# A change to a kernel

A Trainium2 kernel in raw Bass. Each change is traced through the code before it is run; then its result is given, and at the end why.

## The inputs

From the reference program:

~~~python
D_MODEL = 1024
BATCH = 1
SEQ = 1024
DEPTH = 1
CHUNK = 64
N_MIXERS = 3
N_HEADS = 16
HEAD_DIM = D_MODEL // N_HEADS
Q_BLOCK = 128
SG_CHUNK = 128
SG_WIDTH = D_MODEL
SG_GROUPS = 8
SG_GROUP_DIM = SG_WIDTH // SG_GROUPS
CONV_WIDTH = 31
D_FF = 4 * D_MODEL
N_A = (DEPTH + 2) // N_MIXERS
N_B = (DEPTH + 1) // N_MIXERS
N_C = DEPTH // N_MIXERS
EPS = 1e-6
D_MIX = D_MODEL
D_POOL = D_MIX // 4
POOL_WINDOWS = (2, 4, 8, 16)
N_POOL_GROUPS = len(POOL_WINDOWS)
POOL_GROUP = D_POOL // N_POOL_GROUPS
D_RWKV = D_MIX - D_POOL
HEAD_SIZE = 64
N_RWKV_HEADS = D_RWKV // HEAD_SIZE
D_DECAY_LORA = 64
D_AAA_LORA = 64
D_GATE_LORA = 128
D_RWKV_IN = 3 * D_RWKV + D_DECAY_LORA + D_AAA_LORA + D_GATE_LORA
D_IN = D_POOL + D_RWKV_IN
N_GROUPS = 4
EXPERTS_PER_GROUP = 8
N_EXPERTS = N_GROUPS * EXPERTS_PER_GROUP
TOP_K = 2
D_EXPERT = D_MODEL // 4
ROW_BLOCK = 128
LN_EPS = 1e-5
LNX_EPS = 64e-5
DEEPNORM_ALPHA = (2.0 * DEPTH) ** 0.25
DEEPNORM_BETA = (8.0 * DEPTH) ** -0.25
def setup_inputs(seed=0):
    out = dict(first_inputs(seed))
    for name, value in second_inputs(seed + 1).items():
        if name != "x":
            out[name + "_2"] = value
    return out
def setup_inputs(seed=0):
    import zlib
    import numpy as np
    out = dict(_drawn_inputs(seed))
    spreads = {}
    factors = {'norm_mix': 4.219,
     'fox_q_norm': 5.695,
     'fox_k_norm': 6.257,
     'a0_2': 4.622,
     'k_k_2': 23.644,
     'k_a_2': 3.193,
     'lnx_b_2': 28.92,
     'ln1_b_2': 3.768,
     'router_group_b_2': 4.998,
     'router_expert_b_2': 7.635,
     'ln2_b_2': 5.52,
     'w_up_2': 4.148,
     'lnx_g_2': 3.401}
    for name, (base, spread) in spreads.items():
        noise = np.random.default_rng([zlib.crc32(name.encode()), seed]).standard_normal(out[name].shape)
        drawn = base * np.exp(spread * noise) if base else spread * noise
        out[name] = __import__('jax').numpy.asarray(drawn.astype(out[name].dtype))
    for name, factor in factors.items():
        out[name] = (out[name] * factor).astype(out[name].dtype)
    return out
~~~

## The kernel

This version passes the check below. Parts that the changes do not touch are left out, as marked.

~~~python
from contextlib import ExitStack
import concourse.bass as bass
from concourse import mybir
F32 = mybir.dt.float32
BF16 = mybir.dt.bfloat16
I32 = mybir.dt.int32
U32 = mybir.dt.uint32
ALU = mybir.AluOpType
ACT = mybir.ActivationFunctionType
AX = mybir.AxisListType
P = 128
S = 1024
D = 1024
TT = S // P
KT = D // P
NB = 512
# ... lines 17 to 32 left out
    def ps(self, name, shape, dt=F32):
        return self.stack.enter_context(self.nc.psum_tensor(f"{self.tag}_{name}", shape, dt))
    def sem(self, name):
        handle = self.stack.enter_context(self.nc.semaphore(f"{self.tag}_{name}"))
        USED.append(handle)
        return handle
# ... lines 39 to 99 left out
def stage_norm_qkv(nc, x, cols1, w_ada, w_f, b_f, w_qkv, qk_gain, main, xres, modc, cols, silu, hT, wf, fb, ss, f_rows, gates, norm, gain, ident):
# ... lines 101 to 113 left out
    with Scope(nc, "qkv") as s:
        sums = xres
        wq = s.sb("wq", [P, 2, KT, QN])
        small = s.sb("small", [P, 2, HN])
        ps = s.ps("ps", [P, 8, NB])
# ... lines 119 to 145 left out
        tokens, columns = s.sem("tokens"), s.sem("columns")
# ... lines 147 to 160 left out
        with nc.Block() as block:
# ... lines 162 to 273 left out
            def _(act):
# ... lines 275 to 282 left out
                def first(c, i):
# ... lines 284 to 287 left out
                    nc.scalar.copy(first_copy, ps[:, bank_of[c, i, "m1"], 0:HN]).then_inc(taken, 1)
# ... lines 289 to 314 left out
                for r in range(0, 2 * KT, 2):
                    act.wait_ge(turned, r + 1)
                    nc.scalar.copy(hT[:, r % KT, (r // KT) * NB:(r // KT + 1) * NB], ps[:, r % TB, :]).then_inc(taken_a, 1)
                act.wait_ge(mm_mod, 1)
                nc.scalar.copy(mod_rows, ps[:, mod_bank, :]).then_inc(rows_taken, 1)
# ... lines 320 to 326 left out
                nc.scalar.copy(fparts, ps[:, 6:8, :].rearrange("p a b -> p (a b)")).then_inc(f_copied, 1)
# ... lines 328 to 515 left out
        self.at = {}
    def add(self, *key):
        self.at[key] = len(self.at)
# ... lines 519 to 537 left out
def stage_attention(nc, x, xres, qkv, norm, gain, tail, f_rows, w_ada, w_o, silu, ada_acc, ident):
    first = attention_turns()
    with Scope(nc, "att") as s:
# ... lines 541 to 574 left out
        with nc.Block() as block:
# ... lines 576 to 761 left out
            def _(act):
                def take_qk(p, r):
# ... lines 764 to 766 left out
                    if r < 2:
                        nc.scalar.copy(dst, src).then_inc(left[0], 1)
                    else:
                        nc.scalar.activation(dst, src, ACT.Identity, scale=gain[:, 2:3]).then_inc(left[0], 1)
                def take_p(g, c):
# ... lines 772 to 775 left out
                    nc.scalar.copy(probT[g % 2][:, 0, c * NB:c * NB + w], turn[:, 0, 0:w]).then_inc(left[0], 1)
# ... lines 777 to 879 left out
def stage_out_mlp(nc, main, tail, early, w1, w2, w_head, xres, ada_acc, b_ada, cols, modc, gates, ones, ident):
# ... lines 881 to 885 left out
    with Scope(nc, "mlp") as s:
# ... lines 887 to 891 left out
        ps = s.ps("ps", [P, 8, NB])
# ... lines 893 to 899 left out
        sums = [w2s[:, n, :, :].rearrange("p a (b c) -> p (a b) c", c=NB) for n in range(2)]
# ... lines 901 to 987 left out
        with nc.Block() as block:
# ... lines 989 to 1031 left out
            def _(pe):
# ... lines 1033 to 1037 left out
                def out_product(q, name):
# ... lines 1039 to 1046 left out
                    rows, cols_of = {"m1": (main[:, t1, 0:NB], WO11), "m2": (main[:, t1, NB:D], WO21), "m5": (OS1, OT1),
# ... lines 1048 to 1115 left out
                def down_product(g, j, name):
# ... lines 1117 to 1121 left out
                    T, S = down_sum[j % 2][0:3], down_sum[j % 2][3]
# ... lines 1123 to 1187 left out
            def _(act):
# ... lines 1189 to 1210 left out
                def out_first(q):
# ... lines 1212 to 1214 left out
                    nc.scalar.copy(out_copy[q % 2], ps[:, out_bank(q, "m1"), :]).then_inc(out_taken, 1)
# ... lines 1216 to 1231 left out
                for half in range(2):
                    for j in range(FPAIRS):
# ... lines 1234 to 1237 left out
                        nc.scalar.copy(first_copy, ps[:, bank(n, "m1"), 0:QB]).then_inc(taken, 1)
# ... lines 1239 to 1243 left out
                    for g in range(2 * half, 2 * half + 2):
                        if g == 2:
                            for c in range(KT):
                                act.wait_ge(x_turned, c + 1)
                                nc.scalar.copy(hT[:, c, NB:2 * NB], ps[:, 7, :]).then_inc(x_taken, 1)
                        for i in range(7):
                            act.wait_ge(whole, 7 * g + i + 1)
                            nc.scalar.copy(copies[g][:, i, :], ps[:, i, :]).then_inc(copied, 1)
                act.wait_ge(copied, 7 * PASSES)
            @block.vector
            def _(dve):
                def sums_of(n):
                    A11, A12, A21, A22 = (w1s[:, n % 2, k0:k0 + HK, f * P:(f + 1) * P]
                                          for f, k0 in ((0, 0), (0, HK), (1, 0), (1, HK)))
                    S = [sums[n % 2][:, i, :].rearrange("p (k f) -> p k f", k=HK) for i in range(4)]
# ... lines 1259 to 1309 left out
                def down_sums(g, j, i, x):
                    at = FPAIRS * g + j
                    T, S = down_sum[j % 2][0:3], down_sum[j % 2][3]
# ... lines 1313 to 1463 left out
PAIRS = 6
HS = 64
NPAR = 10
MU_R, MU_K, MU_V, W0, A0, K_K, K_A, R_K, LNX_G, LNX_B = range(NPAR)
WIN = 64
WPAIRS = S // P // 2
LEVELS = 6
LN_EPS = 1e-5
LNX_EPS = 64e-5
ALPHA = 2.0 ** 0.25
# ... lines 1474 to 1476 left out
        self.sem, self.names = sem, names.split()
    def at(self, i, name):
        return i * len(self.names) + self.names.index(name) + 1
class Early:
    def __init__(self, scope, par_all):
# ... lines 1482 to 1484 left out
        self.gains = scope.sb("gains", [P, PAIRS * P])
# ... lines 1486 to 1488 left out
def stage_pool(nc, main, tail, early, head_cols, pool_w, inv_count, lora_in, gate, xres, y_dram, ident, pre, A):
# ... lines 1490 to 1492 left out
    with Scope(nc, "pool") as s:
# ... lines 1494 to 1497 left out
        ps = s.ps("ps", [P, 8, NB])
# ... lines 1499 to 1511 left out
        with nc.Block() as block:
# ... lines 1513 to 1566 left out
            def _(act):
                def take(half, n):
                    act.wait_ge(mm, place(half, n) + 1)
                    nc.scalar.copy(z[:, n, PAD + half * NB:PAD + (half + 1) * NB], ps[:, place(half, n), :]).then_inc(copied, 1)
# ... lines 1571 to 1577 left out
                for c in range(KT):
                    act.wait_ge(x_turned, c + 1)
                    nc.scalar.copy(xT[:, c, 0:NB], ps[:, 4 + c % 4, :]).then_inc(x_taken, 1)
# ... lines 1581 to 1585 left out
                nc.scalar.activation(lora_in[0:HS, 0, :], lora_in[0:HS, 0, :], ACT.Tanh).then_inc(bent, 1)
# ... lines 1587 to 1595 left out
            def _(dve):
# ... lines 1597 to 1608 left out
                def pool_sums(half, n):
# ... lines 1610 to 1612 left out
                    for level in range(2 + 2 * n):
                        lo = start + (2 * lag - 1) * half
                        last = level == 1 + 2 * n
                        if last:
                            done(nc.vector.tensor_tensor(dst[HS:P, lo:hi], src[HS:P, lo:hi], src[HS:P, lo - lag:hi - lag], ALU.add))
                            done(nc.vector.tensor_copy(dst[0:HS, lo:hi], src[0:HS, lo:hi]))
# ... lines 1619 to 1643 left out
def stage_rwkv(nc, ps, main, tail, early, pre, w_rkv, lora_up, ln_rows, lora_in, w_mix, ident):
    UT = 2 * P
    UNITS = PAIRS * WPAIRS
# ... lines 1647 to 1650 left out
    with Scope(nc, "rwkv") as s:
        ws, up, par_all, gains, cst, head_of, keep = pre.ws, pre.up, pre.par_all, pre.gains, pre.cst, pre.head_of, pre.keep
        xT, mixT = main[:, :, 2 * D:3 * D], main[:, :, 0:D]
        halves = tail[:, 768:768 + UNITS * NPAR]
# ... lines 1655 to 1682 left out
        ZT = s.sb("ZT", [P, NW, HS])
        ST = s.sb("ST", [P, NW, HS])
        STF = s.sb("STF", [P, HS])
        Y = s.sb("Y", [P, 2, 2, HS])
        YN = s.sb("YN", [P, 2, 2, HS])
        BV = s.sb("BV", [P, 2, 2, HS])
        stats = s.sb("stats", [P, 4, 6])
        mv = s.sb("mv", [P, 4, 2])
        rstd = s.sb("rstd", [P, 3, 4])
        def mixed(u):
            n = min(u, UNITS - 1)
            return mixT[:, 2 + n // WPAIRS, n % WPAIRS * UT:(n % WPAIRS + 1) * UT]
        w_in = [s.sem("w_in_r"), s.sem("w_in_k"), s.sem("w_in_v")]
        mixed_first, rows_in = s.sem("mixed_first"), s.sem("rows_in")
        up_in, cleared, zeroed, mix_in = s.sem("up_in"), s.sem("cleared"), s.sem("zeroed"), s.sem("mix_in")
        pe_l = Steps(s.sem("pe_lora"), "wa")
        pe_a = Steps(s.sem("pe_make"), "g k kk_sum r v gram")
        act_a = Steps(s.sem("act_make"), "w a k k_part g ag ep en ex fac kk_sq kk r r_part v v_part")
        dve_a = Steps(s.sem("dve_make"), "lw scan lm lx ends fac ends_on k sq_max n2 k_a "
                      "r_z sakk A v_z B K r R v carry fac_in")
        pe_w = Steps(s.sem("pe_win"), "turn ak_v x1 t1 x2 t2 " +
                     " ".join(f"x{l}" + " bonus" * (l == 3) + f" t{l}" for l in range(3, TOP)) + f" x{TOP} u{TOP} gh0 gh1 q z own0 "
                     "e0 own1 e1 y_half e2 own2 e3 y")
        act_w = Steps(s.sem("act_win"), "tmkv aw0 aw0_0 aw0_1 b0 b1 b2 b3 tx_0 tx_1 x1 aw1 " + " ".join(f"x{l}" for l in range(2, LEVELS)) +
                      " gh0 gh1 z y0 y1")
# ... lines 1708 to 1713 left out
        dve_y = Steps(s.sem("dve_norm"), "s0 s1 s2 s3 a0 a1 a2 a3 y_eps y_inv y_nb y_out")
# ... lines 1715 to 1718 left out
        def rows(e):
            return slice(e * WIN, (e + 1) * WIN)
        def heads(h):
            return slice(h * HS, (h + 1) * HS)
# ... lines 1723 to 1728 left out
        def wait(eng, steps, unit, name):
            if not (isinstance(unit, int) and unit < 0):
                eng.wait_ge(steps.sem, steps.at(unit, name))
        def each_unit(eng, body, around_last=None):
            for q in range(-1, UNITS + 1):
                last = q % WPAIRS == WPAIRS - 1
                nxt = q + 1 < UNITS
                if q == UNITS and around_last:
                    around_last(0)
                body(q, 0 if last else (q % WPAIRS + 1) * UT, (q + 1) // WPAIRS if last and nxt else None, q > 0, 0 <= q < UNITS, nxt)
                if q == UNITS and around_last:
                    around_last(1)
        with nc.Block() as block:
            @block.sync
            def _(sp):
                for n in range(2):
                    sp.dma_start(main[:, :, D + n * NB:D + (n + 1) * NB], w_mix[n]).then_inc(mix_in, 16)
                for p in range(1, PAIRS):
                    for n in (1, 0, 2):
                        sp.wait_ge(pe_a.sem, pe_a.at((p - 1) * WPAIRS + WPAIRS - 1, "rkv"[n]))
                        sp.dma_start(ws[:, n, :, :], w_rkv[p][:, n, :, :]).then_inc(w_in[n], 16)
                        if n == 0:
                            sp.wait_ge(pe_a.sem, pe_a.at((p - 1) * WPAIRS + WPAIRS - 1, "g"))
                            sp.dma_start(up[:], lora_up[p]).then_inc(up_in, 16)
                sp.wait_ge(mix_in, 32)
                sp.wait_ge(pe_a.sem, pe_a.at(UNITS - 1, "g"))
                for n in range(2):
                    sp.dma_start(lora_in[:, n, :], ln_rows[n].partition_broadcast(P)).then_inc(rows_in, 16)
                sp.wait_ge(rows_in, 32)
            @block.tensor
            def _(pe):
                A_BANK, B_BANK = 6, 7
                def body(q, col, new_pair, prev, win, nxt):
# ... lines 1762 to 1764 left out
                    def decay_and_rate(unit):
                        if unit >= UNITS:
                            return
                        if unit and unit % WPAIRS == 0:
                            pe.wait_ge(up_in, 16 * (unit // WPAIRS))
                        for n in range(2):
                            last = nc.tensor.matmul(ps[:, 4 + n, 0:UT], lhsT=up[heads(n), n, :],
                                                    rhs=lora_in[heads(n), 0, bass.ds(unit % WPAIRS * UT, UT)], start=True, stop=True)
# ... lines 1773 to 1780 left out
                    def project(n, halves):
                        if not nxt:
                            return
                        banks = (A_BANK, 4) if n == 0 else (B_BANK, 1)
                        if 0 in halves:
# ... lines 1786 to 1789 left out
                            else:
                                wait(pe, act_a, u, "g")
                                if win:
                                    wait(pe, act_w, q, "aw1")
                        for at in halves:
# ... lines 1795 to 1800 left out
                        if 2 * KT - 1 in halves:
                            last.then_inc(pe_a.sem, 1)
                    def gram(w):
                        for n in range(2):
                            at = (2 * w + n) * 2 * WIN
                            for i, h, e in quarters(w):
                                last = nc.tensor.matmul(ps[rows(e), 2 + h, at:at + 2 * WIN].rearrange("p (a b) -> p a b", a=2),
                                                        lhsT=KB[heads(h), w, 1 - n, rows(e)],
# ... lines 1809 to 1811 left out
                    if win:
# ... lines 1813 to 1819 left out
                    if nxt:
                        if u < 2:
                            decay_and_rate(u)
                        if new_pair:
                            pe.wait_ge(up_in, 16 * new_pair)
                        wait(pe, act_a, u - 1, "v")
                        wait(pe, act_w, y, "y1")
# ... lines 1827 to 1832 stand in the diff
                        for i, w, h, e, to in crossed():
                            last = nc.tensor.matmul(ps[rows(to), h, w * HS:(w + 1) * HS], lhsT=GM[rows(e), h, w, 2, :],
                                                    rhs=tm[rows(e), w, 2, heads(h)], start=True, stop=True)
                        last.then_inc(pe_w.sem, 1)
                    def sums_by_head(at, rows_of, factor):
                        for w in range(2):
                            for h in range(2):
                                for e in range(HALVES):
                                    last = nc.tensor.matmul(ps[rows(e), h, at + w:at + w + 1],
                                                            lhsT=rows_of[heads(h), w * P + e * WIN:w * P + (e + 1) * WIN],
# ... lines 1843 to 1848 stand in the diff
                            project(0, range(7, 10))
                        if l == 3:
                            if win:
                                wait(pe, act_w, q, "aw1")
                                wait(pe, pool_a, q, "rk")
                                sums_by_head(0, RK, rk_all[:, q, :]).then_inc(pe_w.sem, 1)
                            if nxt:
# ... lines 1856 to 1863 left out
                    def turn_back(bank):
                        if prev:
                            if nxt:
                                wait(pe, dve_a, u, "n2")
                            elif win:
# ... lines 1869 to 1883 left out
                    for l in range(1, LEVELS):
                        if win:
                            wait(pe, dve_w, q, f"ti{l - 1}")
                            for i, w, h, e, to in crossed():
                                last = nc.tensor.matmul(ps[rows(to), 2 + h, w * WIN:(w + 1) * WIN], lhsT=GM[rows(e), h, w, 0, :],
                                                        rhs=TI[rows(e), i, :], start=True, stop=True)
                            last.then_inc(pe_w.sem, 1)
                        between(l)
                        if win:
                            wait(pe, act_w, q, f"x{l}")
                            if l == 1:
                                wait(pe, act_w, q, "tx_1")
                            else:
                                wait(pe, dve_w, q, f"tx{l - 1}")
                            if l == TOP and nxt:
                                wait(pe, dve_a, u, "r_z")
                            for i, w, h, e, at in crossed():
                                if l < TOP:
                                    last = nc.tensor.matmul(ps[rows(e), 2 + h, w * WIN:(w + 1) * WIN], lhsT=TX[rows(at), i, :],
                                                            rhs=XS[rows(at), i, :], start=True, stop=True)
                                else:
                                    last = nc.tensor.matmul(ps[rows(at), 4, i * WIN:(i + 1) * WIN], lhsT=XS[rows(at), i, :],
                                                            rhs=TX[rows(at), i, :], start=True, stop=True)
# ... lines 1907 to 1909 left out
                    if not win:
                        turn_back(5)
                        if nxt:
# ... lines 1913 to 1918 left out
                    wait(pe, act_w, q, "aw1")
                    if nxt:
                        wait(pe, dve_a, u, "n2")
                    for tile in range(2):
                        for i, w, h, e, at in crossed():
                            if w == tile:
                                last = nc.tensor.matmul(ps[rows(e), 4 - 2 * w + h, 0:P], lhsT=TX[rows(at), i, :],
                                                        rhs=AW[rows(at), i, :, :].rearrange("p a b -> p (a b)"), start=True, stop=True)
# ... lines 1927 to 1933 stand in the diff
                        for i, h, e in quarters(w):
                            nc.tensor.matmul(y_out(h, w, e), lhsT=GM[rows(e), h, w, 3, :], rhs=tm[rows(e), w, 2, heads(h)],
                                             start=True, stop=False)
                    def y_from_h(w):
                        for i, h, e in quarters(w):
                            last = nc.tensor.matmul(y_out(h, w, e), lhsT=GM[rows(e), h, w, 1, :], rhs=GH[rows(e), i, 1, :],
                                                    start=False, stop=False)
                        return last
                    def e_from_v(w):
                        for i, h, e in quarters(w):
                            nc.tensor.matmul(e_out(h, w, e), lhsT=tm[rows(e), w, 1, heads(h)], rhs=tm[rows(e), w, 2, heads(h)],
                                             start=True, stop=False)
                    def e_from_h(w):
                        for i, h, e in quarters(w):
                            last = nc.tensor.matmul(e_out(h, w, e), lhsT=tm[rows(e), w, 0, heads(h)], rhs=GH[rows(e), i, 1, :],
# ... lines 1949 to 1953 left out
                                                    start=False, stop=True)
                        last.then_inc(pe_w.sem, 1)
                    def y_state(n):
                        for h in range(2):
                            last = nc.tensor.matmul(y_out(h, n // HALVES, n % HALVES), lhsT=QT[heads(h), n, :], rhs=ST[heads(h), n, :],
                                                    start=False, stop=True)
# ... lines 1960 to 1968 stand in the diff
                    for w in range(2):
                        for i, h, e in quarters(w):
                            last = nc.tensor.matmul(ps[heads(h), 2 + e, w * WIN:(w + 1) * WIN], lhsT=GH[rows(e), i, 0, :],
                                                    rhs=GM[rows(e), h, w, 1, :], start=True, stop=True)
                    last.then_inc(pe_w.sem, 1)
                    wait(pe, dve_w, q, "bon")
                    if prev:
                        wait(pe, dve_y, y, "y_out")
                    if nxt:
                        wait(pe, dve_a, u, "n2")
                        wait(pe, dve_a, u, "v_z")
                    for w in range(2):
                        for i, h, e in quarters(w):
# ... lines 1982 to 1988 stand in the diff
                    wait(pe, pe_w, q, "own0")
                    e_state(0)
                    e_from_v(1)
                    e_from_h(1).then_inc(pe_w.sem, 1)
# ... lines 1993 to 1998 stand in the diff
                        wait(pe, dve_a, u, "R")
                        gram(0)
                    wait(pe, dve_w, q, "st1")
                    wait(pe, pe_w, q, "own1")
                    e_state(2)
                    wait(pe, act_w, q, "y0")
                    y_from_v(1)
                    y_from_h(1).then_inc(pe_w.sem, 1)
# ... lines 2007 to 2009 left out
                    if nxt:
                        gram(1).then_inc(pe_a.sem, 1)
                    wait(pe, pe_w, q, "own2")
                    y_state(2)
                    y_state(3).then_inc(pe_w.sem, 1)
                def mix_first(n):
                    if n == 0:
                        pe.wait_ge(mix_in, 32)
# ... lines 2018 to 2025 stand in the diff
                pe.wait_ge(mixed_first, 2 * KT)
            @block.scalar
            def _(act):
                def body(q, col, new_pair, prev, win, nxt):
                    u, y = q + 1, q - 1
                    def make(*args, **kw):
                        if nxt:
                            nc.scalar.activation(*args, **kw).then_inc(act_a.sem, 1)
                    def copy(steps, dst, src):
                        nc.scalar.copy(dst, src).then_inc(steps.sem, 1)
# ... lines 2036 to 2039 left out
                    def x_out(l):
                        if win:
                            wait(act, pe_w, q, f"x{l}")
                            if l == 1:
                                wait(act, act_w, q, "tx_1")
                            copy(act_w, XS[:].rearrange("p (h w) t -> p h (w t)", h=2), ps[:, 2:4, 0:2 * WIN])
                    if nxt:
                        wait(act, dve_a, u - 1, "fac_in")
                        wait(act, pe_l, u, "wa")
                        make(LW[:], ps[:, 4, 0:UT], ACT.Tanh, bias=halves[:, u * NPAR + W0:u * NPAR + W0 + 1], scale=0.5)
                        make(SA[:], ps[:, 5, 0:UT], ACT.Tanh, bias=halves[:, u * NPAR + A0:u * NPAR + A0 + 1], scale=0.5)
                    if win:
                        wait(act, pe_w, q, "turn")
                        wait(act, pool_w, y, "bv")
                        copy(act_w, tm[:, :, 1:3, :], ps[:, 0:2, 2 * P:4 * P].rearrange("p w (a b) -> p w a b", a=2))
                        copy(act_w, AW[:, 0:2, 0, :], ps[:, 0:2, 0:HS])
                        for e in range(2):
                            copy(act_w, AW[rows(1 - e), 2:4, 0, :], ps[rows(e), 0:2, HS:P])
                        for w in range(2):
                            for h in range(2):
                                nc.scalar.activation(tm[:, w, 0, heads(h)], ps[:, w, P + h * HS:P + (h + 1) * HS], ACT.Identity,
                                                     scale=n2[:, w, h:h + 1]).then_inc(act_w.sem, 1)
                        wait(act, dve_w, q, "tx0")
                        for e in range(2):
                            copy(act_w, TX[rows(1 - e), 2:4, :], XS[rows(e), 2:4, :])
                    if nxt:
                        wait(act, pe_a, u, "k")
                        copy(act_a, Z[:, 1, 1:], bank(7))
                        part_now(MU_K, bank(7))
                        copy(act_a, mixed(u), ps[:, 7, UT:2 * UT])
                    x_out(1)
                    if win:
                        wait(act, pe_w, q, "ak_v")
                        copy(act_w, AW[:].rearrange("p (h w) a d -> p h w a d", h=2)[:, :, :, 1, :],
                             ps[:, 0:2, 0:2 * HS].rearrange("p h (w d) -> p h w d", w=2))
                    if nxt:
                        wait(act, act_a, u, "a")
                        make(AG[:], SA[:], ACT.Identity, bias=rest_ka[:, u * NPAR + K_A:u * NPAR + K_A + 1],
                             scale=halves[:, u * NPAR + K_A:u * NPAR + K_A + 1])
# ... lines 2079 to 2084 left out
                    if nxt:
# ... lines 2086 to 2089 left out
                    if prev:
                        wait(act, dve_y, y, "y_eps")
                        nc.scalar.activation(rstd[:, 1, :], rstd[:, 0, :], ACT.Sqrt).then_inc(act_y.sem, 1)
                    x_out(4)
                    if nxt:
                        wait(act, pe_a, u, "r")
                        copy(act_a, Z[:, 0, 1:], bank(6))
                    if prev:
                        wait(act, dve_y, y, "y_nb")
                        for n in range(4):
                            nc.scalar.activation(YN[:, n // 2, n % 2, :], Y[:, n // 2, n % 2, :], ACT.Identity,
                                                 scale=rstd[:, 1, n:n + 1], bias=rstd[:, 2, n:n + 1]).then_inc(act_y.sem, 1)
                    x_out(5)
                    if nxt:
# ... lines 2104 to 2106 left out
                        copy(act_a, Z[:, 2, 1:], bank(7))
                    if win:
                        for w in range(2):
                            wait(act, pe_w, q, f"gh{w}")
                            copy(act_w, GH[:].rearrange("p (h w) a d -> p h w (a d)", w=2)[:, :, w, :],
                                 ps[:, 4 - 2 * w:6 - 2 * w, 0:P])
                    if nxt:
                        wait(act, dve_a, u, "v_z")
                        part_now(MU_V, Z[:, 2, 1:], KK)
                    if win:
                        wait(act, pe_w, q, "z")
                        copy(act_w, ZT[:].rearrange("p (w e) d -> p w e d", e=HALVES),
# ... lines 2119 to 2125 stand in the diff
            def _(pool):
                def body(q, col, new_pair, prev, win, nxt):
                    u, y = q + 1, q - 1
                    tt = nc.gpsimd.tensor_tensor
                    if prev:
                        gain = gains[:, (y // WPAIRS) * P:(y // WPAIRS + 1) * P].unsqueeze(1).to_broadcast([P, 2, P])
# ... lines 2132 to 2138 left out
                    if win:
                        wait(pool, dve_w, q, "bon")
                        wait(pool, act_w, q, "b3")
                        tt(BV[:], tm[:, :, 2, :].rearrange("p w (h d) -> p w h d", h=2),
                           bon[:].unsqueeze(3).to_broadcast([P, 2, 2, HS]), ALU.mult).then_inc(pool_w.sem, 1)
                    if nxt:
# ... lines 2145 to 2149 left out
            def _(dve):
                tt, ts, stt = nc.vector.tensor_tensor, nc.vector.tensor_scalar, nc.vector.scalar_tensor_tensor
                copy, rec, put = nc.vector.tensor_copy, nc.vector.reciprocal, nc.vector.copy_predicated
# ... lines 2153 to 2159 left out
                def body(q, col, new_pair, prev, win, nxt):
                    u, y = q + 1, q - 1
                    def make(need, ins_of, *args, **kw):
                        if nxt:
# ... lines 2164 to 2166 left out
                    def norm(need, ins_of, *args, **kw):
                        if prev:
                            if need:
                                wait(dve, dve_y, y, need)
                            ins_of(*args, **kw).then_inc(dve_y.sem, 1)
                    def window(need, ins_of, *args, **kw):
                        if win:
# ... lines 2174 to 2179 left out
                    def t_in(l):
                        if l < TOP:
                            get(pe_w, q, f"t{l}", win)
# ... lines 2183 to 2185 left out
                            for e in range(2):
                                window(None, nc.vector.transpose, tail[rows(1 - e), 384:512], tail[rows(e), 128:256])
                        else:
                            get(pe_w, q, f"u{l}", win)
# ... lines 2190 to 2194 left out
                    get(pe_a, q, "gram", win)
                    if win:
# ... lines 2197 to 2212 left out
                    get(act_w, y, "y1", prev)
                    for n in range(4):
                        norm(None, nc.vector.bn_stats, stats[:, n, :], Y[:, n // 2, n % 2, :])
# ... lines 2216 to 2218 left out
                    get(act_a, u, "a", nxt)
# ... lines 2220 to 2223 left out
                    make("lm", copy, ends[:, 1:NW + 1], windows(LM)[:, :, WIN - 1])
                    make("ends", tt, fac_log[:], ends[:, 0:NW], windows(L)[:, :, MID], ALU.add)
                    make("fac", copy, ends[:, 0:1], ends[:, NW:NW + 1])
# ... lines 2227 to 2231 left out
                    get(act_a, u, "k_part", nxt)
                    get(pool_a, q, "rk", win and nxt)
                    make(None, stt, out=K, in0=Z[:, 1, 0:UT], scalar=col_of(MU_K), in1=T0[:], op0=ALU.mult, op1=ALU.add)
                    t_in(2)
                    get(pe_w, q, "bonus", win)
                    get(pool_w, y, "bv", win and prev)
                    get(pe_a, u, "kk_sum", nxt)
                    window(None, copy, bon[:].rearrange("p w h -> p h w"), ps[:, 0:2, 0:2])
                    get(act_w, q, "b3", win and nxt)
                    make(None, ts, n2[:].rearrange("p w h -> p h w"), ps[:, 0:2, 2:4], 2.0, 2e-24, ALU.mult, ALU.max)
                    make("sq_max", rec, n2[:].rearrange("p w h -> p (w h)"), n2[:].rearrange("p w h -> p (w h)"))
                    get(act_a, u, "kk", nxt)
# ... lines 2244 to 2248 left out
                    get(act_a, u, "r", nxt)
# ... lines 2250 to 2253 left out
                    get(act_a, u, "ex", nxt)
                    get(pe_w, q, "turn", win)
                    make(None, stt, out=AR[:, u % 2, 0, :], in0=KK[:], scalar=-1.0, in1=EX[:], op0=ALU.mult, op1=ALU.mult)
                    get(act_a, u, "v", nxt)
                    make(None, tt, Z[:, 2, 1:], ps[:, 1, 0:UT], Z[:, 2, 1:], ALU.add)
                    if prev:
# ... lines 2260 to 2262 left out
                        norm(None, stt, out=gate_then_out, in0=ps[:, 0 if win else 5, 0:UT],
# ... lines 2264 to 2267 left out
                    get(dve_a, q, "fac_in", win)
                    window(None, ts, STF[:], ST[:, 0, :], fac_in[:, 0:1], None, ALU.mult)
                    get(act_a, u, "r_part", nxt)
                    make("r_z", stt, out=R, in0=Z[:, 0, 0:UT], scalar=col_of(MU_R), in1=T0[:], op0=ALU.mult, op1=ALU.add)
                    get(pe_w, q, "q", win)
# ... lines 2273 to 2275 left out
                    def state_in(n):
                        get(pe_w, q, f"e{n}", win)
                        window(f"stf{n}", stt, out=ST[:, n + 1, :], in0=ps[:, (4, 0)[n // HALVES] + n % HALVES, 0:HS],
# ... lines 2279 to 2284 left out
                    get(act_a, u, "v_part", nxt)
                    make("v_z", stt, out=V, in0=Z[:, 2, 0:UT], scalar=col_of(MU_V), in1=KK[:], op0=ALU.mult, op1=ALU.add)
                    make("v", copy, Z[:, :, 0:1], Z[:, :, UT:UT + 1])
                    state_in(2)
                    if new_pair is not None or not nxt:
                        window("st2", nc.vector.memset, STF[:], 0.0)
                        get(pe_w, q, "e3", win)
                        window(None, nc.vector.memset, ST[:, 0, :], 0.0)
                    else:
                        window("st2", ts, STF[:], ST[:, NW - 1, :], fac_exp[:, 0:1], None, ALU.mult)
                        get(pe_w, q, "e3", win)
                        window("stf3", stt, out=ST[:, 0, :], in0=ps[:, HALVES - 1, 0:HS], scalar=fac_exp[:, 0:1], in1=STF[:],
                               op0=ALU.mult, op1=ALU.add)
                    get(act_a, u, "fac", nxt)
                    make(None, copy, fac_in[:], fac_exp[:, 1:NW])
                nc.vector.memset(ends[:], 0.0).then_inc(cleared, 1)
                nc.vector.memset(ST[:], 0.0).then_inc(cleared, 1)
                ts(halves, par_all[:], 0.5, None, ALU.mult).then_inc(cleared, 1)
# ... lines 2303 to 2310 left out
                dve.wait_ge(dve_y.sem, dve_y.at(UNITS - 1, "y_out"))
# ... lines 2312 to 2340 left out
        self.row = scope.sb("row", [P, 6, EXPERTS])
# ... lines 2342 to 2351 left out
def stage_mix_route(nc, ps, mixT, ws, rows, hres, h_dram, w_router, b_router, counts_in, tok_of_row, routing, w_gu, w_d, gu, dn,
# ... lines 2353 to 2356 left out
    row, oh, ei, pos = routing.row, routing.oh, routing.ei, routing.pos
    with Scope(nc, "mixr") as s:
# ... lines 2359 to 2372 left out
        both = s.sb("both", [P, TT, EXPERTS])
        sums = s.sb("sums", [P, TT + 1, EXPERTS])
# ... lines 2375 to 2378 left out
        mm, mm_taken, v, root_ready, rooted, h_ready, h_out = (s.sem(n) for n in
                                                               "mm mm_taken vector_step root_ready rooted h_ready h_out".split())
# ... lines 2381 to 2391 left out
        with nc.Block() as block:
# ... lines 2393 to 2412 left out
            def _(pe):
                def mix(t, n, ks):
                    for k in ks:
                        last = nc.tensor.matmul(ps[:, 2 * (t % 2) + n, :], lhsT=mixT[:, k, t * P:(t + 1) * P], rhs=ws[:, k, n * NB:(n + 1) * NB],
# ... lines 2417 to 2465 left out
                for t in range(1, TT):
                    if t >= 2:
                        pe.wait_ge(mm_taken, t - 1)
# ... lines 2469 to 2482 left out
                pe.wait_ge(mm_taken, TT - 1)
# ... lines 2484 to 2496 left out
            def _(act):
                def take(t):
# ... lines 2499 to 2501 left out
                    for c in range(2):
                        nc.scalar.copy(hT[:, t % 2, 4 * c:4 * c + 4, :],
# ... lines 2504 to 2515 left out
                nc.scalar.copy(first_x[:, 0:NB], ps[:, 0, :]).then_inc(left_turned, 1)
# ... lines 2517 to 2521 left out
            def _(dve):
                step = [0]
                tt, ts, stt, red, ttr = (nc.vector.tensor_tensor, nc.vector.tensor_scalar, nc.vector.scalar_tensor_tensor,
                                         nc.vector.tensor_reduce, nc.vector.tensor_tensor_reduce)
                def done(ins):
                    step[0] += 1
                    ins.then_inc(v, 1)
                    dve.wait_ge(v, step[0])
                def normalise(t):
# ... lines 2531 to 2537 stand in the diff
                        dve.wait_ge(turned, t - 1)
                    layer_norm_steps(nc, dve, h, plain[:, t % 2, :], stats, mv, rows[:, 0, :], rows[:, 1, :], t, done, root_ready, rooted,
                                     plain_ready)
                    dve.sem_inc(h_ready, 1)
                def first_max(vals, iota, scratch, best, index, onehot):
                    done(red(best, vals, AX.X, ALU.max))
# ... lines 2544 to 2619 left out
def stage_experts_combine(nc, h_dram, w_gu, w_d, gu, dn, xg, over, tok_of_row, routing, y_dram, room, more_room, spare, rows, diag, hres,
# ... lines 2621 to 2623 left out
    with Scope(nc, "ex") as s:
# ... lines 2625 to 2641 left out
        cnt, row, blk, soft, gx, in_more, ob = (routing.cnt, routing.row, routing.blk, routing.soft, routing.gx, routing.in_more, routing.ob)
        ps = s.ps("ps", [P, 2 * RING, NB])
        plist, pg, ph, py = (ps[:, 2 * n:2 * n + 2, :] for n in range(4))
# ... lines 2645 to 2647 left out
        pipe, more = Ring(), Ring()
# ... lines 2649 to 2656 left out
        y_out = [s.sem("y_out0"), s.sem("y_out1")]
# ... lines 2658 to 2672 left out
        with nc.Block() as block:
            @block.sync
            def _(sp):
# ... lines 2676 to 2678 left out
                def store(b, n):
                    sp.wait_ge(pipe.y_taken_a, b + 2)
                    sp.wait_ge(pipe.y_taken_v, b + 2)
                    sp.dma_start(y_rows[b], y[:, n % 2, :]).then_inc(y_out[n % 2], 16)
                for n in range(2):
                    sp.dma_start(rows[:, n, :], ln_rows[n].partition_broadcast(P)).then_inc(r_in, 16)
# ... lines 2685 to 2711 left out
            def _(pool):
# ... lines 2713 to 2752 left out
                for n in range(2):
                    pool.wait_ge(y_out[n], 16 * (EXPERTS // 2 + 1))
# ... lines 2755 to 2762 left out
            def _(pe):
                def up(ring, b, n, ks, x=None):
                    for k in ks:
                        last = nc.tensor.matmul(pg[:, n % 2, :], lhsT=(xT[:, n % 2, :] if x is None else x)[:, k * P:(k + 1) * P],
                                                rhs=gu[n][:, k, :], start=(k == 0), stop=(k == KT - 1))
                    if ks[-1] == KT - 1:
# ... lines 2769 to 2855 left out
            def _(act):
                def silu(ring, b, n):
                    nc.scalar.activation(sil[:, n % 2, :], pg[:, n % 2, 0:D_EXP], ACT.Silu).then_inc(ring.silu, 1)
                def take_y(ring, b, n):
                    nc.scalar.copy(y[:, n % 2, NB:], py[:, 1, :]).then_inc(ring.y_taken_a, 1)
# ... lines 2861 to 2864 left out
                def p_take_y(b, n, turn):
                    act.wait_ge(pipe.downed, b + 3)
                    act.wait_ge(y_out[n % 2], 16 * turn)
                    take_y(pipe, b, n)
                act.sem_inc(pipe.y_taken_a, 1)
                for t in range(TT):
                    nc.scalar.activation(hres[:, t, :], hres[:, t, :], ACT.Identity, scale=ALPHA).then_inc(scaled, 1)
# ... lines 2872 to 2882 left out
                act.wait_ge(y_out[0], 16 * (EXPERTS // 2 + 1))
# ... lines 2884 to 2906 left out
            def _(dve):
# ... lines 2908 to 2930 left out
                def p_take_y(b, n, turn):
                    dve.wait_ge(pipe.downed, b + 3)
                    dve.wait_ge(y_out[n % 2], 16 * turn)
                    take_y(pipe, b, n)
                def finish(t):
# ... lines 2936 to 2939 left out
                    nc.vector.scalar_tensor_tensor(out=hres[:, t, :], in0=spare[:, t, :], scalar=mv[:, t, 3:4], in1=rows[:, 1, :],
# ... lines 2941 to 2953 left out
                dve.sem_inc(y_out[0], 16)
                dve.sem_inc(y_out[1], 16)
# ... lines 2956 to 3029 left out
                dve.wait_ge(y_out[0], 16 * (EXPERTS // 2 + 1))
# ... lines 3031 to 3044 left out
                for t in range(TT):
# ... lines 3046 to 3061 left out
                    nc.vector.scalar_tensor_tensor(out=spare[:, t, :], in0=hres[:, t, :], scalar=mv[:, t, 1:2], in1=rows[:, 0, :],
# ... lines 3063 to 3069 left out
    main = scope.sb("main", [P, TT, QKV])
# ... lines 3071 to 3088 left out
def second_program(nc, A, scope, main, tail, early, gates, norm, xres, h_dram, y_dram, out_rows, consts):
    ident, ones, cumul = consts
    with Scope(nc, "mixing") as x:
        with Scope(nc, "pre") as p:
            pre = Early(p, norm.rearrange("p t h -> p (t h)")[:, 0:PAIRS * WPAIRS * NPAR])
            stage_pool(nc, main, tail, early, A["head_cols"], A["pool_w"], A["inv_count"], gates, gates[:, 1, :], xres, y_dram, ident, pre, A)
            ps = x.ps("ps", [P, 8, NB])
# ... lines 3096 to 3137 left out
    per = [mu[0:dr], mu[dr:2 * dr], mu[2 * dr:3 * dr], I["w0_2"][0], I["a0_2"][0], I["k_k_2"][0], I["k_a_2"][0],
           I["r_k_2"][0].reshape(-1), I["lnx_g_2"][0], I["lnx_b_2"][0]]
# ... lines 3140 to 3145 left out
        row, column = (dst, src) if 0 < l < LEVELS - 1 else (src, dst)
# ... lines 3147 to 3191 left out
    I = {k: np.asarray(v) for k, v in inputs.items()}
# ... lines 3193 to 3207 left out
        main, tail, early, gates, norm = first_program(nc, A, g, xres, f_rows, consts)
# ... lines 3209 to 3212 left out
~~~

## The check

Each version is built for the chip and then run in the instruction-level simulator with its race detector on. The run must end, and the outputs must be finite and agree with the reference within bounds. A version can fail by a data race, a semaphore race, a deadlock, NaN or inf, wrong values, a read of memory that it has not written, or a refusal by the build. The simulator fills memory that was never written with NaN and refuses most reads of bytes that still belong to an earlier tile.

## Change 1, to the kernel above

~~~diff
--- before.py
+++ after.py
@@ -1827,6 +1827,11 @@
                         nc.tensor.matmul(ps[:, B_BANK, UT:2 * UT], lhsT=up[:, 2, :], rhs=lora_in[:, 1, bass.ds(col, UT)],
                                          start=True, stop=True).then_inc(pe_a.sem, 1)
                         project_keys()
+                    if win and not nxt:
+                        pe.wait_ge(mix_in, 32)
+                        wait(pe, act_w, y, "y1")
+                        wait(pe, dve_y, (PAIRS - 1) * WPAIRS, "y_out")
+                        mix_second(range(0, 3))
                     if win:
                         wait(pe, act_w, q, "b3")
                         wait(pe, dve_w, q, "gk")
@@ -1843,6 +1848,8 @@
                                                             rhs=factor[heads(h), h:h + 1], start=True, stop=True)
                         return last
                     def between(l):
+                        if win and not nxt:
+                            mix_second(range(l + 2, l + 3))
                         if l == 1:
                             project(0, range(0, 4))
                         if l == 2:
@@ -1927,7 +1934,7 @@
                         last.then_inc(pe_w.sem, 1)
                     turn_back(0)
                     def y_out(h, w, e):
-                        return ps[rows(e), 6 + h, 0:HS]
+                        return ps[rows(e), 6 + h if nxt else 3 + 4 * h, 0:HS]
                     def e_out(h, w, e):
                         return ps[heads(h), (4 if w == 0 else 0) + e, 0:HS]
                     def y_from_v(w):
@@ -1960,9 +1967,7 @@
                         return last
                     if nxt:
                         wait(pe, act_a, u, "v")
-                    else:
-                        wait(pe, act_w, y, "y1")
-                    y_from_v(0)
+                        y_from_v(0)
                     wait(pe, act_w, q, "gh0")
                     e_from_v(0)
                     wait(pe, act_w, q, "gh1")
@@ -1982,7 +1987,8 @@
                             last = nc.tensor.matmul(ps[heads(h), e, w * HS:(w + 1) * HS], lhsT=GH[rows(e), i, 0, :],
                                                     rhs=tm[rows(e), w, 0, heads(h)], start=True, stop=True)
                     last.then_inc(pe_w.sem, 1)
-                    y_from_h(0)
+                    if nxt:
+                        y_from_h(0)
                     e_from_h(0).then_inc(pe_w.sem, 1)
                     wait(pe, act_w, q, "z")
                     wait(pe, dve_w, y, "st3")
@@ -1993,6 +1999,9 @@
                     wait(pe, dve_w, q, "st0")
                     e_state(1)
                     wait(pe, dve_w, q, "q")
+                    if not nxt:
+                        y_from_v(0)
+                        y_from_h(0)
                     y_state(0)
                     y_state(1).then_inc(pe_w.sem, 1)
                     if nxt:
@@ -2018,8 +2027,12 @@
                         wait(pe, act_w, UNITS - 1, "y1")
                         wait(pe, dve_w, UNITS - 1, "st3")
                         wait(pe, dve_y, (PAIRS - 1) * WPAIRS, "y_out")
-                    for k in range(KT):
-                        nc.tensor.matmul(ps[:, n, :], lhsT=mixT[:, k, 0:P], rhs=main[:, k, D + n * NB:D + (n + 1) * NB],
+                        for k in range(KT):
+                            nc.tensor.matmul(ps[:, 0, :], lhsT=mixT[:, k, 0:P], rhs=main[:, k, D:D + NB],
+                                             start=(k == 0), stop=(k == KT - 1)).then_inc(mixed_first, 1)
+                def mix_second(ks):
+                    for k in ks:
+                        nc.tensor.matmul(ps[:, 6, :], lhsT=mixT[:, k, 0:P], rhs=main[:, k, D + NB:D + 2 * NB],
                                          start=(k == 0), stop=(k == KT - 1)).then_inc(mixed_first, 1)
                 pe.wait_ge(cleared, 6)
                 each_unit(pe, body, mix_first)
@@ -2119,7 +2132,7 @@
                              ps[:, 0:HALVES, 0:2 * HS].rearrange("p e (w d) -> p w e d", w=2))
                         for w in range(2):
                             wait(act, pe_w, q, ("y_half", "y")[w])
-                            copy(act_w, Y[:, w, :, :], ps[:, 6:8, 0:HS])
+                            copy(act_w, Y[:, w, :, :], ps[:, 6:8, 0:HS] if nxt else ps[:, 3:8:4, 0:HS])
                 act.wait_ge(cleared, 6)
                 each_unit(act, body)
             @block.gpsimd
@@ -2531,7 +2544,9 @@
                     b = 2 * (t % 2)
                     h = hres[:, t, :]
                     dve.wait_ge(mm, t + 1)
-                    nc.vector.scalar_tensor_tensor(out=h, in0=h, scalar=ALPHA, in1=ps[:, b:b + 2, :].rearrange("p a b -> p (a b)"),
+                    two = ps[:, b:b + 2, :] if t else ps[:, 0:7:6, :]
+                    halves = h.rearrange("p (a b) -> p a b", a=2)
+                    nc.vector.scalar_tensor_tensor(out=halves, in0=halves, scalar=ALPHA, in1=two,
                                                    op0=ALU.mult, op1=ALU.add).then_inc(mm_taken, 1)
                     dve.wait_ge(mm_taken, t + 1)
                     if t >= 2:
~~~

### Trace

1. The hunks in order.
 - PE body, after `project_keys()`: under `win and not nxt`, three waits and `mix_second(range(0, 3))`.
 - `between(l)`: one more `mix_second` term per level.
 - `y_out`: banks 6 and 7 become banks 3 and 7 when `nxt` is false.
 - Three PE hunks: for the last window, `y_from_v(0)` and `y_from_h(0)` move behind the wait on `dve_w` "q", and the old `y1` wait goes.
 - `mix_first`: only bank 0. New `mix_second`: bank 6.
 - ACT: `Y` is read from `ps[:, 3:8:4, 0:HS]` in the last window.
 - `normalise`: tile 0 is read from banks 0 and 6, through 3-D operands.

2. Which trips take the new branch? WPAIRS = 1024 // 128 // 2 = 4, so UNITS = 24 and q runs from -1 to 24. `win` is 0 <= q < 24 and `nxt` is q + 1 < 24, so `win and not nxt` holds only for q = 23. At q = 0 or q = 12, `nxt` is true and `y_out` gives 6 + h, with the old order kept. `mix_second` is defined after `body` but before `each_unit` calls it, so the name exists.

3. Is every k covered once? The first call gives k = 0, 1, 2. `for l in range(1, LEVELS)` calls `between` for l = 1..5, giving `range(l + 2, l + 3)` = 3, 4, 5, 6, 7. That is eight, with start at k = 0 and stop at k = 7. `mix_first(0)` gives eight more at q = 24, and `mix_first(1)` now does nothing. `pe.wait_ge(mixed_first, 2 * KT)` needs 16 and gets 16.

4. Are the product's inputs ready at q = 23? The weights at `main[:, k, D + NB:D + 2 * NB]` come from the second of the two `mix_in` DMAs. The wait for 32 is the full count of both, which is the only value the Trainium skill's DMA page accepts as landed. The left operand is `mixT[:, k, 0:P]`. `mixed(u)` puts pair p in k = 2 + p, and tokens 0..127 belong to that pair's first unit. The latest is unit 20, k = 7, and the PE waits for `dve_y` at (PAIRS - 1) * WPAIRS = 20, "y_out". Earlier pairs have lower counts on the same semaphore. Writes still to come belong to units 22 and 23, at columns 512 and above. k = 0 and 1 are outside the pairs and ready before this stage. No overlap is left.

5. Can these earlier waits deadlock? Unit 20's norm is done in the DVE's q = 21 body, and `act_w` (22, "y1") at the end of ACT's q = 22 body. The latter needs `pe_w` (22, "y"), incremented by `y_state(3)` before PE enters q = 23. The DMAs on `mix_in` are first on the sync queue. Nothing there depends on PE's q = 23, so no cycle forms.

6. Is bank 6 free from there? Its users are A_BANK projections and `y_out`. The projection for unit 23 ran in q = 22 and was read by ACT as `bank(6)`; PE waits for `act_a` "v" of that unit before `y_from_v(0)` of q = 22. Those y products are read by ACT's two copies, and the wait on (22, "y1") covers both. In q = 23 every `project` returns on `if not nxt`, and the new `y_out` gives 3 and 7. A `start` clears only its own bank's bits on its quadrants, so the turns, levels and bonus in banks 0 to 4 leave the open group in bank 6 alone.

7. Is bank 3 free when `y_from_v(0)` writes it? Levels use `2 + h`, and the second gh tile uses 4 - 2 + h, so 2 and 3. ACT reads the latter and PE has waited for "gh1". Then the q product writes `ps[heads(h), 2 + e, ...]`, banks 2 and 3, which the DVE reads for QT. The new calls stand after `wait(pe, dve_w, q, "q")`. The exact DVE lines for q are left out, but this is the count that already guards QT. `gram` would also touch 2 + h, but runs only under `nxt`. Later products use `e_out`, banks 4, 5, 0, 1. Bank 3 is not shared any more.

8. Bank 7: its previous reader is ACT's (22, "y1"), which the removed else branch waited for. The same wait now stands earlier on the same queue, so the protection is kept.

9. Does the delayed y accumulation still have its data and flags? `GM`, `tm` and `GH` of unit 23 are used later by `y_from_v(1)` and `y_from_h(1)` anyway, and no next unit replaces them. The order is v with start=True, h with start=False, then `y_state`. Each (h, e) has its own bank and pair of quadrants. For w = 1, `wait(pe, act_w, q, "y0")` stands before the restart. The named `pe_w` steps stay in number and order: neither moved call carried an increment, own0 still comes from `e_from_h(0)`, and y_half from `y_state(1)`.

10. ACT reads `ps[:, 3:8:4, 0:HS]`: indices 3 and 7, shape [128, 2, 64], equal to `Y[:, w, :, :]`. Partition dim 0 is untouched and the step is along the free dimension, which is legal for an engine. It reads the same order of h as before. Waits on y_half and y precede the copies. While it reads, banks 4 to 6 between them may be in use by others, but those are different banks.

11. At q = 24, `mix_first(0)` writes bank 0 after the waits on "y1", "st3" and "y_out"; `turn_back(5)` uses bank 5. Bank 6 holds its sum into the next stage, and bank 1 no longer carries any.

12. In `normalise(0)`, `ps[:, 0:7:6, :]` gives banks 0 and 6, shape [128, 2, 512]. `halves` is a view of `h` in the same shape, so the low 512 columns meet bank 0 and the high ones bank 6, as the weight columns say. One PSUM tensor input and an in-place SBUF output are fine on VectorE. Could PE overwrite bank 6 first? `mix` of t = 1 uses banks 2 and 3, and t = 2 uses 0 and 1 after `mm_taken`. PE's later work on tile 0 stands behind `mm_taken`, which this read increments. Lines 2417 to 2465 and the turn banks are left out, so an independent early use of bank 6 is not visible. The printed lines show none.

13. Do other readers still expect tile 0 in bank 1? ACT's `first_x` copy reads bank 0, under its own `left_turned` count; no printed line takes bank 1 for tile 0.

14. Weighing: no printed line yields a fault. The riskiest new access is the last window's y product in bank 3, closed by `wait(pe, dve_w, q, "q")`; next is the long-lived sum in bank 6, opened behind `wait(pe, act_w, y, "y1")`. The remaining doubt is a use of bank 6 in the omitted routing lines. The forecast is a pass.

Verdict before the run: it passes the check (chance of passing: 85 in 100).

### Result

The version failed with a data race.

~~~text
PsumBankConflict: PSUM bank conflict (core 0): PE WRITE(mixing_ps) and the earlier PE WRITE(mixing_ps) both use PSUM bank 7, partitions 0-31, and nothing orders them: the earlier instruction is PE instruction #10631 and engine PE is only synchronized with PE instructions through #10614. PSUM collision: two Tensor Engine matmuls from different row tiles (stationary operands at SBUF partitions 0 and 64, tiling mode 64x64) write the same PSUM bank quadrant (partitions 0-63 and 0-63) without ordering. The PE array runs different row tiles of one tiling mode concurrently; on trn2 this is NRT error 1004 (PSUM_COLLISION) at 4 or more fp32 columns per matmul and silently wrong sums at 1-2 columns.
Prior Instruction I-21576 :  PE Matmult out=[dt.float32@mixing_ps_set+3584:[[4096, 64], [1, 64]]] in=[dt.float32@all_tail_set+3392:[[3584, 64], [1, 64]], dt.float32@all_tail_set+2112:[[3584, 64], [1, 64]]] start_tensor_calc=False stop_tensor_calc=False tile_size=(64, 64) tile_position=(0, 0) 
Current Instruction I-21579 :  PE Matmult out=[dt.float32@mixing_ps_set+3584:[[4096, 64], [1, 64]]] in=[dt.float32@rwkv_ST_set+16384:[[256, 64], [1, 64]], dt.float32@rwkv_QT_set+16384:[[256, 64], [1, 64]]] start_tensor_calc=False stop_tensor_calc=True tile_size=(64, 64) tile_position=(64, 0) 
~~~

## Trying a fix

The message sets two PE writes against each other in bank 7 (offset 3584 = 7 * 512), partitions 0-63. I-21576, at tile position (0, 0), is `y_from_h(0)` for h = 1, e = 0. I-21579, at (64, 0), reads `QT` and `ST` and is `y_state(0)` for h = 1. Their row tiles differ, so queue order is not enough. Before the change, `y_from_h(0)` stood ahead of the matmul that increments "own0", and the PE waited for "own0" before `y_state(0)`. The change moved it behind that wait. The repair tried here supplies a completed increment with the moved product and a PE wait before `y_state(0)`. `mixed_first` serves: it stands at 8 after `mix_second`, and an extra `pe_w` step would shift its numbering. The w = 1 products keep their "own2" wait.

~~~diff
--- before.py
+++ after.py
@@ -2002,5 +2002,6 @@
                     if not nxt:
                         y_from_v(0)
-                        y_from_h(0)
+                        y_from_h(0).then_inc(mixed_first, 1)
+                        pe.wait_ge(mixed_first, KT + 1)
                     y_state(0)
                     y_state(1).then_inc(pe_w.sem, 1)
@@ -2037,5 +2038,5 @@
                 pe.wait_ge(cleared, 6)
                 each_unit(pe, body, mix_first)
-                pe.wait_ge(mixed_first, 2 * KT)
+                pe.wait_ge(mixed_first, 2 * KT + 1)
             @block.scalar
             def _(act):
~~~

Eight `mix_second` increments plus the one on `y_from_h(0)` make 9, so the wait ends only after all the moved products; the eight of `mix_first` make 17, which the last wait now asks for. All increments come from the PE, earlier in its own queue, so no deadlock arises. The `pe_w` numbering stays. The remaining risk is a second fault in the routing stage, where the left-out lines may use bank 6 or expect tile 0 in bank 1. Chance of passing: 82 in 100.

The patched version passed the check.

The run confirms that a completed increment on the moved `y_from_h(0)`, waited for before `y_state(0)`, removes the report; the patched version was not run on a chip. It cures the fault for both halves, in banks 3 and 7. In the last window the PE now waits for these products before it issues the next one. Both hunks ran together, so the new final count of `2 * KT + 1` is not proven alone.

## Why change 1 failed

The PSUM page of the Trainium skill decides: TensorE writes from different row tiles of one tiling mode may not meet in one bank and quadrant unordered. `lhsT=GM[rows(e), ...]` follows e and `lhsT=QT[heads(h), n, :]` follows h, so they cross whenever h differs from e. The own-engine wait on "own0" protected these lines before. At 64 fp32 columns a chip is exposed to error 1004; not run there.

The trace in hindsight. Step 9 went wrong. It says "Each (h, e) has its own bank and pair of quadrants" and checks flags and output places, never the stationary operand's partitions. It took queue order to be enough between writes that accumulate into one place.

The same step notes that "own0 still comes from `e_from_h(0)`" and counts that as harmless. The number of the step was kept, but what it covered was not: its increment now precedes the moved products.

Step 7 closed bank 3 through `wait(pe, dve_w, q, "q")`. That holds for earlier contents of the bank, but says nothing about products issued after the wait. Step 14 took that access for the riskiest, called it closed by that wait, and never weighed TensorE against itself. Its sentence "no printed line yields a fault" is false: the printed bodies of `y_from_h` and `y_state` show the fault.

To carry over. When matmuls that write one PSUM bank and quadrant are moved, whether or not they accumulate into one output, compare the start partitions of their stationary operands. If the row tiles differ in one tiling mode, find the completion wait or explicit drain between them and, for a wait, check that the increment it counts comes with or after the last matmul of the earlier group.
